# A change to a kernel

A Trainium2 kernel in Tile. Each change is traced through the code before it is run; then its result is given, and at the end why.

## The inputs

From the reference program:

~~~python
D_MODEL = 1024
BATCH = 1
SEQ = 512
DEPTH = 1
PLE_DIM = 256
RMS_EPS = 1e-6
ROPE_THETA = 10000.0
RET_HEADS = 8
RET_DK = D_MODEL // RET_HEADS
RET_DV = 2 * RET_DK
RET_CHUNK = 128
RET_QK_W = RET_HEADS * RET_DK
RET_V_W = RET_HEADS * RET_DV
NSA_HEADS = 16
NSA_GROUPS = 2
NSA_HPG = NSA_HEADS // NSA_GROUPS
NSA_DH = 64
NSA_Q_W = NSA_HEADS * NSA_DH
NSA_KV_W = NSA_GROUPS * NSA_DH
NSA_GATE_W = 3 * NSA_HEADS
CMP_LEN = 32
CMP_STRIDE = 16
CMP_HIDDEN = 256
SEL_BLOCK = 64
SEL_TOPN = 8
WINDOW = 512
NSA_QBLOCK = 64
FORCE_SCORE = 1e6
NEG_INF = -1e30
MLP_HIDDEN = 4 * D_MODEL
IN_SPLITS = [RET_QK_W, RET_QK_W, RET_V_W, RET_V_W, NSA_Q_W] + [NSA_KV_W] * 6 + [NSA_GATE_W]
D_IN = sum(IN_SPLITS)
kernel_name = "hybrid_retention_nsa_gated_block"
_drawn_inputs = setup_inputs
def setup_inputs(seed: int = 0) -> dict:
    key = jax.random.key(seed)
    ks = jax.random.split(key, 24)
    nrm = lambda k, shape, fan_in: jax.random.normal(k, shape, jnp.float32) * (fan_in ** -0.5)
    gain = lambda k, shape: 1.0 + 0.02 * jax.random.normal(k, shape, jnp.float32)
    L = DEPTH
    offs = jax.random.randint(ks[2], (BATCH, 1), 0, 1024, dtype=jnp.int32)
    return {
        "x": jax.random.normal(ks[0], (BATCH, SEQ, D_MODEL), jnp.float32),
        "p": jax.random.normal(ks[1], (DEPTH, BATCH, SEQ, PLE_DIM), jnp.float32),
        "positions": offs + jnp.arange(SEQ, dtype=jnp.int32)[None, :],
        "norm_mix_g": gain(ks[3], (L, D_MODEL)),
        "w_in": nrm(ks[4], (L, D_MODEL, D_IN), D_MODEL),
        "ret_gn_g": gain(ks[5], (L, RET_V_W)),
        "w_ret_o": nrm(ks[6], (L, RET_V_W, D_MODEL), RET_V_W),
        "cmp_pe_k": 0.1 * jax.random.normal(ks[7], (L, CMP_LEN, NSA_DH), jnp.float32),
        "cmp_k_w1": nrm(ks[8], (L, CMP_LEN * NSA_DH, CMP_HIDDEN), CMP_LEN * NSA_DH),
        "cmp_k_w2": nrm(ks[9], (L, CMP_HIDDEN, NSA_DH), CMP_HIDDEN),
        "cmp_pe_v": 0.1 * jax.random.normal(ks[10], (L, CMP_LEN, NSA_DH), jnp.float32),
        "cmp_v_w1": nrm(ks[11], (L, CMP_LEN * NSA_DH, CMP_HIDDEN), CMP_LEN * NSA_DH),
        "cmp_v_w2": nrm(ks[12], (L, CMP_HIDDEN, NSA_DH), CMP_HIDDEN),
        "w_nsa_o": nrm(ks[13], (L, NSA_Q_W, D_MODEL), NSA_Q_W),
        "w_merge_gate": nrm(ks[14], (L, D_MODEL, 2 * D_MODEL), D_MODEL),
        "w_out": nrm(ks[15], (L, D_MODEL, D_MODEL), D_MODEL),
        "norm_mlp_g": gain(ks[16], (L, D_MODEL)),
        "w_mlp_up": nrm(ks[17], (L, D_MODEL, MLP_HIDDEN), D_MODEL),
        "w_mlp_down": nrm(ks[18], (L, MLP_HIDDEN, D_MODEL), MLP_HIDDEN),
        "norm_ple_g": gain(ks[19], (L, D_MODEL)),
        "w_ple_gate": nrm(ks[20], (L, D_MODEL, D_MODEL), D_MODEL),
        "w_ple_proj": nrm(ks[21], (L, PLE_DIM, D_MODEL), PLE_DIM),
        "norm_final_g": gain(ks[22], (D_MODEL,)),
    }
def setup_inputs(seed=0):
    import zlib
    import numpy as np
    out = dict(_drawn_inputs(seed))
    spreads = {}
    factors = {'norm_mix_g': 4.362,
     'ret_gn_g': 8.0,
     'cmp_pe_k': 22.559,
     'cmp_pe_v': 30.16,
     'norm_mlp_g': 12.611,
     'norm_ple_g': 200.0,
     'norm_final_g': 22.487,
     'w_ple_gate': 21.688,
     'p': 8.0,
     'w_ple_proj': 8.0}
    for name, (base, spread) in spreads.items():
        noise = np.random.default_rng([zlib.crc32(name.encode()), seed]).standard_normal(out[name].shape)
        drawn = base * np.exp(spread * noise) if base else spread * noise
        out[name] = __import__('jax').numpy.asarray(drawn.astype(out[name].dtype))
    for name, factor in factors.items():
        out[name] = (out[name] * factor).astype(out[name].dtype)
    return out
~~~

## The kernel

This version passes the check below. Parts that the changes do not touch are left out, as marked.

~~~python
from contextlib import ExitStack
import numpy as np
import concourse.bass as bass
import concourse.tile as tile
from concourse import mybir
F32 = mybir.dt.float32
F32R = mybir.dt.float32r
I32 = mybir.dt.int32
AF = mybir.ActivationFunctionType
ALU = mybir.AluOpType
AX = mybir.AxisListType
PSUM = bass.MemoryType.PSUM
P = 128
S = 512
D = 1024
KT = D // P
NH = 8
NQ = 4
# ... lines 19 to 27 left out
C_ID, C_CADD, C_C01 = 0, 128, 256
C_INVR, C_SGNR, C_INVN, C_SGNN = 288, 289, 291, 292
C_COLS = 294
G_MIX, G_MLP, G_PLE, G_GN = 0, 8, 16, 24
class Piece:
    def __init__(self, src, n=1024, width=512, keep=None, mark=0):
# ... lines 34 to 39 stand in the diff
        i = c0 // self.width
        c = slice(c0 - i * self.width, c1 - i * self.width)
        return self.hi[i][:, c], self.lo[i][:, c]
class Item:
    def __init__(self, cost, pe=None, post=None, parts=(), look=None, apart=False, eager=False):
        self.cost, self.pe, self.post, self.parts = cost, pe, post, tuple(parts)
        self.apart = apart
        self.eager = eager
        self.look = (4 - len(self.parts) if self.parts else 0) if look is None else look
def weave(a, b):
    ta, tb = sum(i.cost for i in a) or 1, sum(i.cost for i in b) or 1
    out, ca, cb = [], 0.0, 0.0
    a, b = list(a), list(b)
    while a or b:
        if not b or (a and ca / ta <= cb / tb):
            ca += a[0].cost
            out.append(a.pop(0))
        else:
            cb += b[0].cost
            out.append(b.pop(0))
    return out
class Op:
    def __init__(self, eng, cost, fn, deps=(), prio=0.0, take=(), give=()):
        self.eng, self.cost, self.fn, self.deps, self.prio = eng, cost, fn, [d for d in deps if d], prio
        self.take, self.give = tuple(take), tuple(give)
        self.end = None
def arrange(ops, rings):
    lag = {"pe": 0.2, "act": 0.15, "dve": 0.15, "pool": 0.15, "dma": 0.0}
    free = dict.fromkeys(lag, 0.0)
    ring = {tag: [] for tag in rings}
    slot, out = {}, []
# ... lines 71 to 93 left out
        op.end = free[op.eng] = t + op.cost
# ... lines 95 to 104 left out
def _layer_kernel(ctx, tc, a, out):
    nc = tc.nc
    pe, act, dve, pool, sp = nc.tensor, nc.scalar, nc.vector, nc.gpsimd, nc.sync
    ctx.enter_context(tc.manual_schedule())
    open_pools = {}
    P_ = {}
    def open_(name, **kw):
        g = tc.tile_pool(name=name, reuse_waits="tile", **kw)
        P_[name] = g.__enter__()
        open_pools[name] = g
        return P_[name]
    def close(*names):
        for n in names:
            open_pools.pop(n).__exit__(None, None, None)
    const = open_("const", bufs=1)
    wp = open_("wp", bufs=2)
    sm = open_("sm", bufs=2)
    dram = open_("dram", bufs=1, space=bass.MemoryType.DRAM)
    psp = open_("psp", bufs=1, space=PSUM)
    def bank(tag, shape=(P, S)):
        return psp.tile(list(shape), F32, tag=tag, name="ps_" + tag, bufs={"s": 2, "t": 2}.get(tag, 1))
    psp.tile([P, 2 * S], F32, tag="s", name="ps_s", bufs=2)
    order, pieces_ = [], []
    deferred = []
    done, issued = set(), [0]
    def issue(p):
# ... lines 131 to 142 stand in the diff
        if p.keep:
            return P_[p.keep].tile([P, c.stop - c.start], F32R, name=f"{tag}_{p.keep}_{p.mark}_{i}")
        return wp.tile([P, c.stop - c.start], F32R, tag=tag, name=tag, bufs=4)
    def split_part(p, i, low=True, eng=dve):
        if not p.width and p.keep:
            return
# ... lines 149 to 151 left out
        c = slice(i * p.width, min((i + 1) * p.width, p.n))
        if i not in p.hi:
            p.hi[i] = part_tile(p, i, c, "hi")
            act.activation(p.hi[i], p.raw[:, c], AF.Copy)
        if low and i not in p.lo:
            p.lo[i] = part_tile(p, i, c, "lo")
            eng.tensor_tensor(p.lo[i], p.raw[:, c], p.hi[i].bitcast(F32), op=ALU.subtract)
            if c.stop == p.n and not p.keep:
                used(p)
    def used(p):
        done.add(p)
        while issued[0] < len(pieces_) and (issued[0] < 3 or pieces_[issued[0] - 3] in done):
            issue(pieces_[issued[0]])
    def defer(fn):
        deferred.append(fn)
    def run(items):
        for it in items:
            order.extend(it.parts)
        for p, _ in order:
            if p not in pieces_ and not p.keep:
                pieces_.append(p)
        n = 0
        for it in items:
            for _ in it.parts:
                if not it.apart:
                    split(n)
                n += 1
            if it.pe:
                it.pe()
            for p, _ in it.parts:
                if not p.width and not p.keep:
                    used(p)
            if it.post and it.eager:
                it.post()
            ahead, j = it.look, n
            while ahead and j < len(order) and (order[j][0].raw is not None or order[j][0].keep):
                ahead -= bool(order[j][0].width)
                split(j, ahead > 0)
                j += 1
            if it.pe and it.cost > 0.25:
                for fn in [deferred.pop(0) for _ in range(len(deferred))]:
# ... lines 193 to 202 stand in the diff
        mats = [(pieces[(k + off) // 8], (k + off) % 8 * P, k) for k in range(nk)]
        its, seen = [], set()
        for part in np.array_split(np.arange(nk), nsub):
            mine = [mats[i] for i in part]
            new = []
            for p, c, _ in mine:
                for q in p.parts(c, c + P):
                    if q not in seen:
                        seen.add(q)
                        new.append(q)
            def go(mine=mine):
                if "ps" not in st:
                    st["ps"] = bank(tag)
                x = get()
                for p, c, k in mine:
                    mm3(st["ps"], *p.cols(c, c + P), *x[k], k == 0, k == nk - 1)
            fin = (lambda: post(st["ps"])) if part[-1] == nk - 1 else None
            its.append(Item(0.65 * len(mine), go, fin, new))
        return its
# ... lines 222 to 242 left out
    def parts(pool_, t, tag, name, late=False, **kw):
        hi = pool_.tile(list(t.shape), F32R, tag=tag + "h", name=name + "h", **kw)
        lo = pool_.tile(list(t.shape), F32R, tag=tag + "l", name=name + "l", **kw)
        act.activation(hi, t, AF.Copy)
        low = lambda: dve.tensor_tensor(lo, t, hi.bitcast(F32), op=ALU.subtract)
        if late:
            defer(low)
        else:
            low()
        return hi, lo
    T = {"blk": {}}
    cst = const.tile([P, C_COLS], F32, name="cst")
    gains = const.tile([P, 40], F32, name="gains")
    ident = cst[:, C_ID : C_ID + P]
    ident_r = const.tile([P, P], F32R, name="ident_r")
    mask_r = const.tile([P, 256], F32R, name="mask_r")
    ones = const.tile([P, 2], F32, name="ones")
# ... lines 260 to 268 stand in the diff
            T["ss"] = ps
        def after():
            v = sm.tile([P, NQ], F32, tag=tag + "v", name="v")
# ... lines 272 to 280 stand in the diff
    items = []
    add = items.append
    def tables():
        H = S // 2
        def angles():
            ang, kk, kh = T["tb"] = [*(P_["n1"].tile([P, S], F32, name=f"tb{i}") for i in range(2)), P_["nx"].tile([P, S], F32, tag="nr1", name="tb2")]
            dve.tensor_copy(kk[:, 0:H], T["pos_i"])
            for i, ci in enumerate((C_INVN, C_INVR)):
                dve.tensor_scalar_mul(ang[:, i * H : (i + 1) * H], kk[:, 0:H], cst[:, ci : ci + 1])
            dve.tensor_scalar(kk, ang, float(1.0 / (2 * np.pi)), MAGIC, op0=ALU.mult, op1=ALU.add)
            dve.tensor_scalar_add(kk, kk, -MAGIC)
        def turns_():
# ... lines 293 to 295 left out
            dve.tensor_tensor(kk, kk, kh, op=ALU.subtract)
        folds = [(c, x) for c in (TWO_PI_1, TWO_PI_2, TWO_PI_3) for x in (2, 1)]
        def folded(last):
            ang, kk, kh = T["tb"]
            for c, x in folds[3 * last : 3 * last + 3]:
                dve.scalar_tensor_tensor(ang, T["tb"][x], -c, ang, op0=ALU.mult, op1=ALU.add)
            if last:
                dve.tensor_scalar(ang, ang, -3.1415925, 3.1415925, op0=ALU.max, op1=ALU.min)
                act.activation(kk, ang, AF.Abs)
        def ends(n, name, cs, o):
            ang, kk, _ = T["tb"]
            s_ = slice(n * H, n * H + H)
# ... lines 308 to 323 left out
    def start():
# ... lines 325 to 334 left out
        nx = open_("nx", bufs=1, side="right")
# ... lines 336 to 357 left out
        T["acc"] = ap.tile([P, S], F32, name="acc")
# ... lines 359 to 363 left out
    def square_x(k):
        sq = T["acc"] if k == 0 else P_["a0"].tile([P, S], F32, tag="sq", name="sq", bufs=2)
        act.activation(sq, T["xT"][:, k, :], AF.Square)
        if k:
            dve.tensor_tensor(T["acc"], T["acc"], sq, op=ALU.add)
    add(Item(0, start))
    for nh in range(2):
        for t in range(NQ):
            def go(nh=nh, t=t):
                w = w_pp[nh]
                T["pp"] = bank("dvss"[t])
                q = slice(t * P, (t + 1) * P)
                for k in range(2):
                    mm3(T["pp"], T["p"][k][0][:, q], T["p"][k][1][:, q], *w.cols(k * S, (k + 1) * S), k == 0, k == 1)
            def post(nh=nh, t=t):
# ... lines 379 to 385 left out
                    dve.tensor_scalar_mul(sb, T["pp"], 0.5)
# ... lines 387 to 391 left out
            if (nh, t) == (0, 3):
                bc = over_partitions("n0", lambda: T["rb"])
# ... lines 394 to 408 left out
    def rope_nsa(ps, scale=1.0, add=True):
        t1 = P_["nx"].tile([P, S], F32, tag="nr1", name="nr1")
        t2 = P_["nx"].tile([P, S], F32, tag="nr2", name="nr2")
# ... lines 412 to 416 left out
        pool.tensor_tensor(t1, t1, t2, op=ALU.add)
# ... lines 418 to 427 left out
    for k in range(KT):
        add(Item(0, None, lambda k=k: make_h(k + 2) if k + 2 <= KT else None))
        def go(k=k):
            if k == 0:
                T["nv"] = [bank(x, (P, NV)) for x in ("d", "v", "s", "s")]
            w = w_nv[k // 3].cols(k % 3 * NV, (k % 3 + 1) * NV)
            for t in range(NQ):
                q = slice(t * P, (t + 1) * P)
                mm3(T["nv"][t], T["h"][k][0][:, q], T["h"][k][1][:, q], *w, k == 0, k == KT - 1)
        add(Item(1.5, go, post_nv if k == KT - 1 else None, w_nv[k // 3].parts(k % 3 * NV, (k % 3 + 1) * NV) if k > 1 else (), 2))
    def cmp_start():
        n1 = open_("n1", bufs=1)
# ... lines 440 to 454 left out
        p.raw = T["o_ret"][:, 2 * c : 2 * c + 2, :].rearrange("p a b -> p (a b)")
# ... lines 456 to 473 left out
    def post_kc(ps):
        t1 = rope_nsa(ps)
# ... lines 476 to 482 left out
        def post(ps):
            t1 = rope_nsa(ps, 0.125)
            defer(lambda: take(t1))
# ... lines 486 to 501 left out
    def compress(i):
        w1 = w_cmp[i]
        st = {}
        its = []
        for c2 in range(2):
            def go(c2=c2):
                if c2 == 0:
                    st["pc"] = bank("st"[i])
                for c in (2 * c2, 2 * c2 + 1):
                    for j in range(4):
                        jj = 4 * c + j
                        r0 = 64 * (j % 2)
                        pe.matmul(st["pc"][r0 : r0 + 62, 0:256], T["blk"][i][:, jj, 0:62], w1[c].raw[:, j * 256 : (j + 1) * 256], start=jj < 2, stop=jj >= 14)
# ... lines 515 to 523 left out
                dve.tensor_tensor(pc[0:62], pc[0:62], st["pc"][0:62, 0:256], op=ALU.add)
                pc = pc[0:62]
                sq = st["sq"] = n1.tile([64, 256], F32, tag="gl1", name="gl1")
# ... lines 527 to 530 left out
        def gelu():
            sq = st["sq"]
# ... lines 533 to 578 left out
    def rope_ret(h, which):
        def post(ps):
            rw = P_["rw"]
            t1 = rw.tile([P, S], F32, tag="t1", name="rope1")
            t2 = rw.tile([P, S], F32, tag="t2", name="rope2")
            cos, sin = T["cos_r"], T["sin_r"]
            dve.tensor_tensor(t1, ps, cos, op=ALU.mult)
            dve.tensor_tensor(t2[0:64], ps[64:128], sin[64:128], op=ALU.mult)
            dve.tensor_tensor(t2[64:128], ps[0:64], sin[0:64], op=ALU.mult)
            dve.tensor_tensor(t1, t1, t2, op=ALU.add)
            R[h][which] = parts(rw, t1, "r" + which, "r" + which, late=True)
        return post
    def head_dense(h):
        its = []
# ... lines 593 to 595 left out
        for e in range(2):
            def post_g(ps, e=e):
                th = P_["rw"].tile([P, S], F32, tag="t3", name="th")
# ... lines 599 to 613 left out
        for k2 in range(4):
            def go(k2=k2):
                if k2 == 0:
                    R[h]["pv"] = [bank("d", (P, 2, 256)), bank("v", (P, 2, 256))]
                if k2 == 2:
                    R[h]["dec"] = P_["rw"].tile([P, S], F32, tag="dec", name="dec")
                    sp.dma_start(R[h]["dec"], a["decay"][h])
                for t in range(NQ):
                    q = slice(t * P, (t + 1) * P)
                    for k in (2 * k2, 2 * k2 + 1):
                        w = wv[k // 4].cols(k % 4 * 256, (k % 4 + 1) * 256)
                        mm3(R[h]["pv"][t // 2][:, t % 2, :], T["h"][k][0][:, q], T["h"][k][1][:, q], *w, k == 0 and t % 2 == 0, k == KT - 1 and t % 2 == 1)
# ... lines 626 to 629 left out
    def head_core(h):
        r = R[h]
        r["in"] = []
        its = []
        def inner(m2):
            def go():
                r["pi"] = [bank("t"), bank("t")]
                for i in range(2):
                    mb = 2 * m2 + i
                    c = slice(mb * P, (mb + 1) * P)
                    (qh, ql), (kh, kl) = r["q"], r["k"]
                    mm3(r["pi"][i][:, : S - mb * P], kh[:, c], kl[:, c], qh[:, mb * P :], ql[:, mb * P :], True, True)
            def post():
                for i in range(2):
                    mb = 2 * m2 + i
                    n = S - mb * P
                    t = P_["rw"].tile([P, S], F32, tag="t4", name="inn", bufs=2)
                    dve.tensor_tensor(t[:, :n], r["pi"][i][:, :n], r["dec"][:, :n], op=ALU.mult)
                    r["in"].append(parts(P_["rw"], t[:, :n], f"in{mb}", "in", late=True))
            return Item(0.8, go, post)
        its += [inner(0), inner(1)]
        def go():
            po = r["po"] = bank("s", (P, NQ, 256))
            vh, vl = r["v"]
            for nb in range(NQ):
                for mb in range(nb + 1):
                    ih, il = r["in"][mb]
                    c = slice((nb - mb) * P, (nb - mb + 1) * P)
                    mm3(po[:, nb, :], ih[:, c], il[:, c], vh[:, mb, :], vl[:, mb, :], mb == 0, mb == nb)
        def post():
# ... lines 660 to 669 left out
            on = r["on"] = P_["rw"].tile([P, NQ, 256], F32, tag="on", name="on")
# ... lines 671 to 691 left out
        its.append(Item(0.9, turn, gated, eager=h == NH - 1))
        return its
    def ret_out(pr):
        its = []
        for n2 in range(KT // 2):
            p = Piece(a["w_ret_o"][pr, n2])
            for i in range(2):
                n = 2 * n2 + i
                def post(ps, n=n):
                    o = T["o_ret"][:, n, :]
                    if pr == 0:
                        act.activation(o, ps, AF.Copy)
                    else:
                        dve.tensor_tensor(o, ps, o, op=ALU.add)
                its += dense("dv"[i], [p], (lambda: R[2 * pr]["ret"] + R[2 * pr + 1]["ret"], 4), post, 1, off=4 * i)
        return its
    def mixed(dense_items, core_items, at=(2, 4, 5, 8)):
        o, core, n = [], dict(zip(at, core_items)), 0
        for it in dense_items:
            o.append(it)
            if it.cost > 2:
                n += 1
                if n in core:
                    o.append(core.pop(n))
        return o + list(core.values())
    d0 = head_dense(0)
    sil0, g0, v0, qk0 = d0[0], d0[1:5], d0[5:9], d0[9:13]
    c1, c0 = compress(1), compress(0)
    tb = table_items
    block_items = lambda i: [Item(0, None, lambda g=g: blocks(i, (g,))) for g in range(2)]
    b1, b0 = block_items(1), block_items(0)
# ... lines 723 to 730 stand in the diff
        if h % 2 == 0:
            items += ret_out(h // 2 - 1)
    q_cat = [None] * 4
    def q_rope(quad, pr, ps):
        st = {}
        def turn():
            st["t"], st["t2"] = rope_nsa(ps(), add=False)
        def both():
            pool.tensor_tensor(st["t"], st["t"], st["t2"], op=ALU.add)
        def hi():
            if pr == 0:
                q_cat[quad] = P_["q"].tile([P, 4, S], F32R, tag="q", name="qcat")
            for o in range(2):
                r_ = slice(64 * o, 64 * o + 64)
                act.activation(q_cat[quad][r_, 2 * pr + o, :], st["t"][r_], AF.Copy)
        def lo():
            for o in range(2):
                r_ = slice(64 * o, 64 * o + 64)
                o_ = slice(64 * (1 - o), 64 * (1 - o) + 64)
                qc = q_cat[quad][:, 2 * pr + o, :]
                pool.tensor_tensor(qc[o_], st["t"][r_], qc[r_].bitcast(F32), op=ALU.subtract)
        return turn, both, hi, lo
    def q_items(i, tag):
        def post(ps):
            turn, both, hi, lo = q_rope(i // 2, i % 2, lambda: ps)
            turn()
            both()
            defer(lambda: (hi(), lo()))
# ... lines 759 to 763 left out
    def att_start():
        close("rt")
        nf = open_("nf", bufs=1, side="right")
# ... lines 767 to 772 left out
    class Unit:
        def __init__(self, quad, qt):
            self.quad, self.qt, self.g = quad, qt, quad // 2
            self.qs = slice(qt * P, (qt + 1) * P)
            self.nk = (qt + 1) * P
            self.blocks = [(kb, br) for kb in range(qt + 1) for br in range(2)]
            if qt == 3:
                self.spans, self.base = [(0, 512, 32), (512, 1024, 544)], 0
            else:
                self.spans, self.base = [(224, 512, 0)] + ([(512, 512 + 256 * qt, 288)] if qt else []), 256
            self.t, self.pt = {}, {}
# ... lines 784 to 845 left out
        def scale(self, i):
# ... lines 847 to 888 left out
        def ops(self, index, q_ready, before):
# ... lines 890 to 895 left out
            cols = sum(hi - lo for lo, hi, _ in self.spans)
            tag = f"pr{qt}"
            s, mx, ex = [], [], []
            for j in range(4):
                first = j == 0
# ... lines 901 to 909 left out
            scale = [op("pool", 1.0, lambda i=i: self.scale(i), [gated]) for i in range(nb)]
# ... lines 911 to 913 left out
            last = op("pe", 0.22, self.out_c, [lc], take=["v"], give=[("pch", hc)])
            first, t = last, tc_
            for i in range(nb):
# ... lines 917 to 919 left out
                last = op("pe", 0.43, lambda i=i: self.out(i), [lo, last], give=[("pth", hi), ("ptl", lo)])
# ... lines 921 to 923 left out
    def fill_ops(p, prio, post):
# ... lines 925 to 929 left out
        raw = op("dma", 3.5, None, take=["raw"])
# ... lines 931 to 934 left out
        last = None
        for k, it in enumerate(dense("d", [p], hs, lambda ps: st.update(ps=ps), 8)):
            i = k // 4
            last = op("pe", 0.65, it, [los[i], last], take=["d"] * (k == 0), give=[("hi", his[i]), ("lo", los[i])] * (k % 4 == 3))
            if k == 0:
                first = last
        post(op, lambda: st["ps"], last, first)
        return out
    def gate_ret(n, prio):
        o = lambda: T["o_ret"][:, n, :]
        def post(op, ps, last, first):
            th = op("act", 0.48, lambda: act.activation(ps(), ps(), AF.Tanh, scale=0.5), [last])
            op("dve", 0.66, lambda: dve.scalar_tensor_tensor(o(), ps(), 1.0, o(), op0=ALU.add, op1=ALU.mult), [th], give=[("d", first)])
        return fill_ops(Piece(a["w_merge_gate"][n]), prio, post)
    th = {}
    def gate_nsa(n, prio):
        def tanh(ps):
            th[n] = P_["th"].tile([P, S], F32, tag="th", name="th")
            act.activation(th[n], ps(), AF.Tanh, scale=0.5)
        def post(op, ps, last, first):
            op("act", 0.48, lambda: tanh(ps), [last], give=[("d", first)])
# ... lines 956 to 958 left out
    def q_fill(i, prio):
        quad, pr = i // 2, i % 2
        def post(op, ps, last, first):
            rope, both, hi, lo = q_rope(quad, pr, ps)
            r = op("dve", 2.0, rope, [last], take=["nr"], give=[("d", first)])
            x = op("pool", 1.25, both, [r])
            h = op("act", 1.04, hi, [x], take=["q"] * (pr == 0))
            if pr == 0:
                q_taken[quad] = h
            q_done[quad].append(op("pool", 2.46, lo, [h], give=[("nr", r)]))
        return fill_ops(Piece(a["w_nsa"][4 + i]), prio, post)
    units = [Unit(quad, qt) for quad in range(4) for qt in (0, 3, 2, 1)]
    fill = [gate_ret(n, at) for n, at in enumerate((6.5, 18, 7.5, 18, 11, 1.5, 15.5, 1))]
    fill += [gate_nsa(n, at) for n, at in enumerate((15, 10, -2))]
    fill += [q_fill(4 + n, at) for n, at in enumerate((-1.5, 4.5, 4.5, 8.5))]
    for quad in (0, 1):
        q_taken[quad] = Op("dma", 0.0, None, take=["q"])
    ops = [q_taken[0], q_taken[1]] + sum(fill, [])
    scored, turned = {}, None
    for i, u in enumerate(units):
# ... lines 979 to 981 left out
    for quad, s_ in scored.items():
        ops.append(Op("dma", 0.0, None, s_, give=[("q", q_taken[quad])]))
    rings = {"s": 2, "t": 2, "v": 1, "d": 1, "pth": 2, "ptl": 2, "pch": 1, "ol": 1, "raw": 3, "hi": 4, "lo": 4, "nr": 1, "q": 2}
    rings.update({f"pr{qt}": 1 for qt in range(NQ)})
    ops = arrange(ops, rings)
    for i, op in enumerate(ops):
        if isinstance(op.fn, Item):
            op.fn.apart, op.fn.look, op.fn.cost = True, 0, 0
            add(op.fn)
        elif op.fn:
            add(Item(0, op.fn))
        if i == len(ops) - 12:
            add(Item(0, look=2))
    ms = []
# ... lines 996 to 1003 stand in the diff
    def next_bank():
        turn_[0] += 1
        return BANKS[turn_[0] % len(BANKS)]
    add(Item(0, merge_start))
    def nsa_parts(quad):
        for p in range(2):
            T["nsa_p"].append(parts(P_["np"], T["nsa"][quad][:, p, :], f"n{quad}{p}", "np"))
    def gate_items(n):
        def post(ps):
            th[n] = P_["mw"].tile([P, S], F32, tag="th", name="th", bufs=3 + 2)
            act.activation(th[n], ps, AF.Tanh, scale=0.5)
        return dense(next_bank(), [Piece(a["w_merge_gate"][8 + n])], hs, post)
    def merge_items(n):
        def post_m(ps):
            t = P_["mw"].tile([P, S], F32, tag="t", name="mt")
            dve.scalar_tensor_tensor(t, th[n], 1.0, ps, op0=ALU.add, op1=ALU.mult)
            dve.tensor_tensor(t, t, T["o_ret"][:, n, :], op=ALU.add)
            hi = P_["mp"].tile([P, S], F32R, name=f"m_hi{n}")
            lo = P_["mp"].tile([P, S], F32R, name=f"m_lo{n}")
            act.activation(hi, t, AF.Copy, scale=0.5)
            dve.scalar_tensor_tensor(lo, t, 0.5, hi.bitcast(F32), op0=ALU.mult, op1=ALU.subtract)
            ms.append((hi, lo))
        return dense(next_bank(), [Piece(a["w_nsa_o"][n])], (lambda: T["nsa_p"], KT), post_m)
    for q, it in enumerate(gate_items(3) + gate_items(3 + 1)):
        items += [it, Item(0, None, lambda q=q: nsa_parts(q))]
    for n in range(KT):
        items += merge_items(n)
# ... lines 1031 to 1049 stand in the diff
        else:
            sq = P_["ew"].tile([P, S], F32, tag="sq", name="sq")
            act.activation(sq, x, AF.Square)
            dve.tensor_tensor(T[acc], T[acc], sq, op=ALU.add)
    for n in range(KT):
        def load_x(n=n):
            T["xs", n] = P_["ew"].tile([P, S], F32, tag="xs", name="xs")
# ... lines 1057 to 1114 stand in the diff
    def turn_x(t, f2):
        f = slice(f2 * S, (f2 + 1) * S)
        def go():
# ... lines 1118 to 1138 stand in the diff
            act.activation(sq[:, : c1 - c0], x(), AF.Square, accum_out=T["ss2"][:, t, col : col + 1])
            if gained_:
                pool.tensor_tensor(x(), x(), T["gf"][:, f], op=ALU.mult)
        return gate_, take, square
    def deliver(t, cols):
        st = {}
        def factors():
            ss = T["ss2"][:, t, :]
            v = sm.tile([P, 1], F32, tag="fv", name="fv")
            dve.tensor_scalar(v, ss[:, 0:1], 1.0 / D, EPS, op0=ALU.mult, op1=ALU.add)
            for c in range(1, cols):
                dve.scalar_tensor_tensor(v, ss[:, c : c + 1], 1.0 / D, v, op0=ALU.mult, op1=ALU.add)
            st["r"] = rsqrt(v, 1, "fn")
        def scaled():
# ... lines 1153 to 1166 stand in the diff
    def ple(nh, t, k, ps, c0=0, c1=S):
        kk = k % 2
        w = w_pg[nh][k // 2].cols(kk * S + c0, kk * S + c1)
        mm3(ps[:, : c1 - c0], T["gx"][k][0][:, t * P : (t + 1) * P], T["gx"][k][1][:, t * P : (t + 1) * P], *w, k == 0, k == KT - 1)
    first = []
    for k in range(KT):
        for t in range(NQ):
            def go(k=k, t=t):
                if k == t == 0:
                    for i, x in enumerate(("d", "v", "s", "s")):
                        pw[0, i] = bank(x)
                ple(0, t, k, pw[0, t])
            first.append(Item(0.65, go, None, [(w_pg[0][k // 2], k % 2)] if t == 0 else ()))
            if k > 1 and t % 2:
                first.append(Item(0.0, None, lambda i=2 * (k - 2) + t // 2: split_part(w_pg[1][i // 2], i % 2, True, pool)) if 2 * (k - 2) + t // 2 < 8 else Item(0))
    turns = [turn_x(t, f2) for f2 in range(2) for t in range(NQ)]
    items += weave(first[:16], turns[:4])
    items += [token_rstd(("acc2",), "n2"), Item(0, None, rhalf)]
    items += weave(first[16:], turns[4:])
    behind = []
    f_ = [finish(t, 0, S, lambda t=t: pw[0, t], 0) for t in range(NQ)]
    behind.append(f_[0][0])
# ... lines 1189 to 1192 left out
    for t in range(NQ):
        for c0, c1 in ([(0, S)] if t < NQ - 1 else [(0, S // 2), (S // 2, S)]):
            for k2 in range(4):
                def go(t=t, c0=c0, c1=c1, k2=k2):
                    if k2 == 0:
                        pw[1, t, c0] = bank(next(banks))
                    for k in (2 * k2, 2 * k2 + 1):
                        ple(1, t, k, pw[1, t, c0], c0, c1)
# ... lines 1201 to 1245 left out
def layout(x, p, positions, norm_mix_g, w_in, ret_gn_g, w_ret_o, cmp_pe_k, cmp_k_w1, cmp_k_w2, cmp_pe_v, cmp_v_w1, cmp_v_w2,
# ... lines 1247 to 1249 left out
    col = np.cumsum([0, 1024, 1024, 2048, 2048, 1024] + [128] * 6 + [48])
# ... lines 1251 to 1254 left out
    def cols(v):
        return v.reshape(-1, P).T
# ... lines 1257 to 1285 left out
        "w_mlp_up": _tiles(w_mlp_up[0])[0],
# ... lines 1287 to 1304 left out
~~~

## The check

Each version is built for the chip and then run in the instruction-level simulator with its race detector on. The run must end, and the outputs must be finite and agree with the reference within bounds. A version can fail by a data race, a semaphore race, a deadlock, NaN or inf, wrong values, a read of memory that it has not written, or a refusal by the build. The simulator fills memory that was never written with NaN and refuses most reads of bytes that still belong to an earlier tile. Tile gives a tile its slot at its first write; tiles of one tag take their slots in the order in which the code first writes them, while other ready work may be reordered; a deadlock over slots is found when the kernel is built. The race detector takes semaphore waits and drains, with what follows from them, as order. Queue order serves between TensorE's matmuls and transposes, except in the row-tile case below; on another engine it does not order a compute instruction's write after an earlier compute instruction's read, whatever the distance. It also counts as data races, when nothing orders them, two engines on one PSUM bank and 32-partition quadrant, reads included; two matmuls from different row tiles of one tiling mode into one bank and quadrant; and two Pool instructions in which different Q7 cores both read or both write the same 16 partitions, the cores being counted from each operand's start partition. A wait on an engine's compute instruction covers its earlier compute instructions. Most reads of SBUF or PSUM bytes last written under another tensor's name are refused, padding included.

## Change 1, to the kernel above

~~~diff
--- before.py
+++ after.py
@@ -34,6 +34,13 @@
         self.src, self.n, self.width = src, n, width
         self.keep, self.mark = keep, mark
         self.raw, self.hi, self.lo = None, {}, {}
+    def load(self, sp):
+        if isinstance(self.src, list):
+            for i, x in enumerate(self.src):
+                w = self.n // len(self.src)
+                sp.dma_start(self.raw[:, i * w : (i + 1) * w], x)
+        else:
+            sp.dma_start(self.raw, self.src)
     def parts(self, c0=0, c1=None):
         return [(self, i) for i in range(c0 // self.width, -(-(c1 or self.n) // self.width))] if self.width else [(self, 0)]
     def cols(self, c0, c1):
@@ -131,12 +138,12 @@
         if p.keep:
             if p.raw is None:
                 p.raw = P_[p.keep].tile([P, p.n], F32, name=f"raw_{p.keep}_{p.mark}")
-                sp.dma_start(p.raw, p.src)
+                p.load(sp)
         elif p.raw is None:
             assert pieces_[issued[0]] is p
             issued[0] += 1
             p.raw = wp.tile([P, p.n], F32, tag="raw", name="raw", bufs=3)
-            sp.dma_start(p.raw, p.src)
+            p.load(sp)
     def split(n, low=True, eng=dve):
         split_part(*order[n], low, eng)
     def part_tile(p, i, c, tag):
@@ -193,10 +200,10 @@
                     fn()
             if it.post and not it.eager:
                 it.post()
-    def mm3(ps, sh, sl, mh, ml, first, last):
-        pe.matmul(ps, sh, mh, start=first, stop=False)
-        pe.matmul(ps, sh, ml, start=False, stop=False)
-        pe.matmul(ps, sl, mh, start=False, stop=last)
+    def mm3(ps, sh, sl, mh, ml, first, last, again=False):
+        pe.matmul(ps, sh, mh, start=first, stop=False, skip_group_check=again)
+        pe.matmul(ps, sh, ml, start=False, stop=False, skip_group_check=again)
+        pe.matmul(ps, sl, mh, start=False, stop=last, skip_group_check=again)
     def dense(tag, pieces, xs, post, nsub=2, off=0):
         st = {}
         get, nk = xs
@@ -260,9 +267,17 @@
     half_pi = const.tile([P, 1], F32, name="half_pi")
     gate = const.tile([P, NQ, 48], F32, name="gate")
     pp_dram = dram.tile([P, NQ, D], F32, name="pp_dram")
-    def token_rstd(accs, tag):
+    w_up = a["w_mlp_up"].rearrange("(q i) k (j c) -> i j q k c", i=2, j=2)
+    sums = {x: dram.tile([16, P, S], F32, name=f"sum_{x}") for x in ("s1", "s2", "s3", "s4")}
+    def sum_steps(q):
+        d = {x: t[q].rearrange("q k c -> (q k) c") for x, t in sums.items()}
+        w = lambda i, j: w_up[i, j, q]
+        t = {x: t[q] for x, t in sums.items()}
+        todo = [("s1", w(1, 1), False), ("s3", w(0, 0), False), ("s1", w(1, 0), True), ("s3", w(1, 0), True), ("s2", w(0, 0), False), ("s2", t["s1"], True), ("s4", w(0, 1), False), ("s4", t["s2"], True)]
+        return [lambda x=x, src=src, add_=add_: pool.dma_start(t[x], src, **(dict(accum_op=ALU.add, max_dma_last_dim=4 * S) if add_ else {})) for x, src, add_ in todo]
+    def token_rstd(accs, tag, where="t"):
         def sums():
-            ps = bank("t")
+            ps = bank(where)
             for t in range(NQ):
                 for i, acc in enumerate(accs):
                     pe.matmul(ps[:, 2 * t : 2 * t + 2], T[acc][:, t * P : (t + 1) * P], ones[:, 0:2], start=i == 0, stop=i == len(accs) - 1)
@@ -272,9 +287,9 @@
             dve.tensor_scalar(v, T["ss"][:, 0 : 2 * NQ].rearrange("p (t o) -> p t o", o=2)[:, :, 0], 1.0 / D, EPS, op0=ALU.mult, op1=ALU.add)
             T[tag] = rsqrt(v, NQ, tag)
         return Item(0.3, sums, after)
-    def over_partitions(tag, dst):
+    def over_partitions(tag, dst, where="t"):
         def go():
-            T["bc"] = bank("t")
+            T["bc"] = bank(where)
             for t in range(NQ):
                 pe.matmul(T["bc"][:, t * P : (t + 1) * P], T[tag][:, t : t + 1].broadcast_to([P, P]), ident, start=True, stop=True)
         return Item(0.9, go, lambda: act.activation(dst(), T["bc"], AF.Copy))
@@ -723,8 +738,17 @@
     items += [vc[0], tb[0], vc[1], Item(0, lambda: close("a0")), Item(0, ret_start), tb[1], v0[0], tb[2], v0[1], tb[3], v0[2], tb[4], b1[0]]
     items += [v0[3], tb[5], b1[1], Item(0, None, round_consts), kc[0], tb[6], kc[1], tb[7], ks[0], c1[0], ks[1], kw[0], c1[1], kw[1], c1[2], b0[0]]
     items += [sil0, g0[0], b0[1], g0[1], c1[3], g0[2], c0[0], g0[3], c1[4], c0[1], qk0[0], c0[2], qk0[1], c0[3], qk0[2], qk0[3], c0[4]]
+    folds_ = sum((sum_steps(slice(i, i + 2)) for i in range(0, 16, 2)), [])
+    def among(its, steps):
+        o, n = [], 0
+        for i, it in enumerate(its):
+            o.append(it)
+            while n < len(steps) * (i + 1) // len(its):
+                o.append(Item(0, None, steps[n]))
+                n += 1
+        return o
     for h in range(1, NH):
-        its = mixed(head_dense(h), head_core(h - 1))
+        its = among(mixed(head_dense(h), head_core(h - 1)), folds_[64 * (h - 1) // 7 : 64 * h // 7])
         if h == 1:
             its.append(Item(0, lambda: close("n1")))
         items += its
@@ -996,8 +1020,8 @@
     def merge_start():
         close("aw", "q", "kv")
         T["nsa_p"] = []
+        open_("mp", bufs=1)
         open_("np", bufs=1)
-        open_("mp", bufs=1, side="right")
         open_("mw", bufs=2, side="right")
     BANKS = ("d", "v", "t", "t", "s", "s")
     turn_ = [2]
@@ -1031,19 +1055,65 @@
         if n + 3 + 2 < KT:
             items += gate_items(n + 3 + 2)
     def out_start():
-        close("mw", "np", "oret")
-        xp = open_("xp", bufs=1)
+        close("mw", "np", "th", "nf", "nx", "h")
+        xp = open_("xp", bufs=1, side="right")
         T["x1"] = [xp.tile([P, S], F32, name=f"x1_{n}") for n in range(KT)]
-        T["gx"] = [(xp.tile([P, S], F32R, name=f"gx_hi{n}"), xp.tile([P, S], F32R, name=f"gx_lo{n}")) for n in range(KT)]
-        T["rb1"] = xp.tile([P, S], F32, name="rb1")
-        open_("ew", bufs=2)
+        T["rb2"] = xp.tile([P, S], F32, name="rb2")
+        T["gt"] = {}
+        for k in range(KT // 2):
+            for i in range(4):
+                T["gt"][i, k] = [xp.tile([P, S], F32R, tag=f"gt{x}{i}{k}", name="gt") for x in "hl"]
+        T["gf32"] = {}
+        open_("gp", bufs=1)
+        open_("ew", bufs=2, side="right")
     add(Item(0, out_start))
-    def gained(n, g, acc):
-        hi, lo = T["gx"][n]
+    SEVEN = ("x00", "x10", "x11", "t1", "t2", "t3", "t4")
+    def seventh(x, k):
+        i = SEVEN.index(x)
+        hi, lo = T["gt"][i // 2, k]
+        c = slice(i % 2 * (S // 2), i % 2 * (S // 2) + S // 2)
+        return hi[:, c], lo[:, c]
+    def taken(x, k, v, sign=1.0):
+        hi, lo = seventh(x, k)
+        act.activation(hi, v, AF.Copy, scale=sign)
+        if sign == 1.0:
+            defer(lambda: dve.tensor_tensor(lo, v, hi.bitcast(F32), op=ALU.subtract))
+        else:
+            defer(lambda: dve.scalar_tensor_tensor(lo, v, sign, hi.bitcast(F32), op0=ALU.mult, op1=ALU.subtract))
+    def combined(n, g):
         x = T["x1"][n]
-        gc = gains[:, g + n : g + n + 1]
-        act.activation(hi, x, AF.Copy, scale=gc)
-        dve.scalar_tensor_tensor(lo, x, gc, hi.bitcast(F32), op0=ALU.mult, op1=ALU.subtract)
+        H = S // 2
+        k = n % 4
+        if n < 4:
+            t = T["gf32"][k] = P_["gp"].tile([P, S], F32, name=f"gf{k}")
+            act.activation(t, x, AF.Copy, scale=gains[:, g + n : g + n + 1])
+            taken("x00", k, t[:, :H])
+            def differ():
+                d = T["gd", k] = P_["gp"].tile([P, H], F32, name=f"gd{k}")
+                dve.tensor_tensor(d, t[:, :H], t[:, H:], op=ALU.subtract)
+                taken("t1", k, d)
+            differ()
+            return
+        t = P_["ew"].tile([P, S], F32, tag="t1", name="gf")
+        act.activation(t, x, AF.Copy, scale=gains[:, g + n : g + n + 1])
+        t0, d = T["gf32"][k], T["gd", k]
+        taken("x10", k, t[:, :H])
+        taken("x11", k, t[:, H:])
+        dve.tensor_tensor(d, d, t[:, H:], op=ALU.add)
+        taken("t2", k, d, -1.0)
+        dve.tensor_tensor(t0[:, H:], t[:, H:], t0[:, H:], op=ALU.subtract)
+        taken("t3", k, t0[:, H:])
+        dve.tensor_tensor(t0[:, :H], d, t[:, :H], op=ALU.subtract)
+        taken("t4", k, t0[:, :H])
+    def gained(n, g, acc, seven=False):
+        x = T["x1"][n]
+        if seven:
+            combined(n, g)
+        else:
+            hi, lo = T["gx"][n]
+            gc = gains[:, g + n : g + n + 1]
+            act.activation(hi, x, AF.Copy, scale=gc)
+            dve.scalar_tensor_tensor(lo, x, gc, hi.bitcast(F32), op0=ALU.mult, op1=ALU.subtract)
         if n == 0:
             T[acc] = P_["ew"].tile([P, S], F32, tag="acc", name="acc")
             act.activation(T[acc], x, AF.Square)
@@ -1057,58 +1127,112 @@
             sp.dma_start(T["xs", n], a["xT"][:, n, :])
         def post_x(ps, n=n):
             dve.tensor_tensor(T["x1"][n], ps, T["xs", n], op=ALU.add)
-            gained(n, G_MLP, "acc1")
+            gained(n, G_MLP, "acc1", True)
         add(Item(0, load_x))
         items += dense(next_bank(), [Piece(a["w_out"][n])], (lambda: ms, KT), post_x)
-    gxs = (lambda: T["gx"], KT)
     hid = {}
-    def up(hf, i):
-        def post(ps):
-            t = P_["ew"].tile([P, S], F32, tag="t1", name="relu")
-            dve.scalar_tensor_tensor(t, ps, 0.0, T["rb1"], op0=ALU.max, op1=ALU.mult)
-            hi = P_["hid"].tile([P, S], F32R, tag=f"hh{i}", name="hh")
-            lo = P_["hid"].tile([P, S], F32R, tag=f"hl{i}", name="hl")
-            act.activation(hi, t, AF.Square)
-            dve.tensor_tensor(t, t, t, op=ALU.mult)
-            dve.tensor_tensor(lo, t, hi.bitcast(F32), op=ALU.subtract)
-            hid[hf, i] = hi, lo
-        return dense(("d", "v", "s", "s")[i % 4], [Piece(a["w_mlp_up"][16 * hf + i])], gxs, post)
+    H = S // 2
+    class UpPair:
+        def __init__(self, q):
+            self.q = q
+            self.w = {"m1": w_up[0, 0, q], "m2": w_up[0, 1, q], "p4": w_up[1, 1, q], "p5": sums["s1"][q], "p6": sums["s2"][q], "p7": sums["s3"][q], "p3": sums["s4"][q]}
+        def product(self, name, piece, col):
+            ps_, x, first = {"p5": ("b", "t1", True), "m1": ("a", "x00", True), "m2": ("c", "x10", True), "p6": ("a", "t2", False), "p3": ("b", "x11", False),
+                             "p7": ("a", "t3", False), "p4": ("a", "t4", False)}[name]
+            def go():
+                if first:
+                    tag = {"a": "dv"[self.q % 2], "b": "t", "c": "s"}[ps_]
+                    setattr(self, ps_, bank(tag, (P, H)))
+                ps = getattr(self, ps_)
+                for k in range(4):
+                    mm3(ps, *piece.cols(col + k * P, col + k * P + P), *seventh(x, k), first and k == 0, k == 3, not first)
+            return Item(1.4, go, getattr(self, "after_" + name, None), piece.parts(col, col + S))
+        def after_p5(self):
+            self.s5 = P_["ew"].tile([P, H], F32, tag="sq", name="s5")
+            act.activation(self.s5, self.b, AF.Copy)
+        def after_m1(self):
+            self.s = P_["ew"].tile([P, S], F32, tag="xs", name="s12")
+            act.activation(self.s[:, :H], self.a, AF.Copy)
+        def after_m2(self):
+            self.r0 = P_["ew"].tile([P, S], F32, tag="t1", name="r0")
+            dve.tensor_tensor(self.r0[:, :H], self.c, self.s[:, :H], op=ALU.add)
+        def after_p6(self):
+            act.activation(self.s[:, H:], self.a, AF.Copy)
+        def after_p3(self):
+            dve.tensor_tensor(self.r0[:, H:], self.b, self.s[:, H:], op=ALU.add)
+            self.squares(0, self.r0)
+        def after_p7(self):
+            self.r1 = P_["ew"].tile([P, S], F32, tag="acc", name="r1")
+            dve.tensor_tensor(self.r1[:, H:], self.a, self.s5, op=ALU.add)
+        def after_p4(self):
+            dve.tensor_copy(self.r1[:, :H], self.a)
+            self.squares(1, self.r1)
+        def squares(self, i, t):
+            n = 2 * (self.q % 8) + i
+            hi = P_["hid"].tile([P, S], F32R, tag=f"hh{n}", name="hh")
+            lo = P_["hid"].tile([P, S], F32R, tag=f"hl{n}", name="hl")
+            dve.scalar_tensor_tensor(t, t, 0.0, t, op0=ALU.min if i else ALU.max, op1=ALU.mult)
+            act.activation(hi, t, AF.Copy)
+            defer(lambda: dve.tensor_tensor(lo, t, hi.bitcast(F32), op=ALU.subtract))
+            hid[self.q // 8, n] = hi, lo
+    def ups(hf):
+        qs = [UpPair(8 * hf + i) for i in range(8)]
+        order_ = [("p5", 0), ("m1", 0), ("p5", 1), ("m1", 1), ("m2", 0)]
+        for i in range(6):
+            order_ += [("p6", i)] + [("m1", i + 1)] * (i > 0) + [("p3", i), ("p7", i), ("p5", i + 2), ("m2", i + 1), ("p4", i)]
+        order_ += [("p6", 6), ("m1", 7), ("p3", 6), ("m2", 7), ("p7", 6), ("p6", 7), ("p4", 6), ("p7", 7), ("p3", 7), ("p4", 7)]
+        assert len(order_) == 56
+        out_ = []
+        for i in range(0, 56, 2):
+            pc = Piece([qs[q].w[x] for x, q in order_[i : i + 2]])
+            out_ += [qs[q].product(x, pc, c * S) for c, (x, q) in enumerate(order_[i : i + 2])]
+        return out_
     def down(hf, n):
         def post(ps):
             x = T["x1"][n]
-            dve.tensor_tensor(x, ps, x, op=ALU.add)
+            t = P_["ew"].tile([P, S], F32, tag="t1", name="dn")
+            dve.tensor_tensor(t, ps, T["rb2"], op=ALU.mult)
+            dve.tensor_tensor(x, x, t, op=ALU.add)
             if hf == 1:
+                if n == 0:
+                    T["gx"] = [tuple(P_["xp"].tile([P, S], F32R, tag=f"gt{x}{i % 4}{i // 4}", name="gx") for x in "hl") for i in range(KT)]
                 gained(n, G_PLE, "acc2")
         ps_ = [Piece(a["w_mlp_down"][hf, n, c]) for c in range(2)]
         return dense(("d", "v", "s", "s")[n % 4], ps_, (lambda: [hid[hf, i] for i in range(16)], 16), post, 4)
-    bc = over_partitions("n1", lambda: T["rb1"])
-    ups = [up(0, i) for i in range(16)]
-    posts = []
-    for u in ups[:2]:
-        posts.append(u[-1].post)
-        u[-1].post = None
+    def over_squared():
+        it = over_partitions("n1", lambda: T["rb2"], "s")
+        it.post = lambda: act.activation(T["rb2"], T["bc"], AF.Square)
+        return it
     def mlp_start():
-        close("mp", "th", "nf", "nx", "h")
-        fp = open_("fp", bufs=1, side="right")
-        T["ppf"] = fp.tile([P, NQ, D], F32, name="pp")
+        close("gp", "mp", "oret")
+        fp = open_("fp", bufs=1)
         T["gf"] = fp.tile([P, D], F32, name="gf")
-        T["x2t"] = fp.tile([P, NQ, D], F32, name="x2t")
         T["ss2"] = fp.tile([P, NQ, 3], F32, name="ss2")
-        open_("hid", bufs=1, side="right")
+        open_("hid", bufs=1)
     def load_pp():
-        sp.dma_start(T["ppf"], pp_dram)
+        xp = P_["xp"]
+        free = [f"gt{x}{i}{k}" for k in (2, 3) for i in range(4) for x in "hl"]
+        T["x2"] = [xp.tile([P, S], F32R, tag=free[i], name="x2t").bitcast(F32) for i in range(8)]
+        T["pp8"] = [xp.tile([P, S], F32R, tag=free[8 + i], name="ppx").bitcast(F32) for i in range(8)]
+        for i in range(8):
+            sp.dma_start(T["pp8"][i], pp_dram[:, i // 2, i % 2 * S : i % 2 * S + S])
         sp.dma_start(T["gf"], a["norm_final_g"].broadcast_to([P, D]))
+    def x2(t, c0, c1):
+        i = c0 // S
+        return T["x2"][2 * t + i][:, c0 - i * S : c1 - i * S]
+    def pp(t, c0, c1):
+        i = c0 // S
+        return T["pp8"][2 * t + i][:, c0 - i * S : c1 - i * S]
     add(Item(0, mlp_start))
-    items += ups[0] + [token_rstd(("acc1",), "n1")] + ups[1]
-    items += [bc, ups[2][0], Item(0, None, posts[0]), ups[2][1], ups[3][0], Item(0, None, posts[1]), ups[3][1]]
-    items += sum(ups[4:], [])
+    u0 = ups(0)
+    items += u0[:8] + [token_rstd(("acc1",), "n1", "s")] + u0[8:16] + [over_squared()] + u0[16:]
     items += sum((down(0, n) for n in range(KT)), [])
-    add(Item(0, load_pp))
-    items += sum((up(1, i) for i in range(16)), [])
-    items += sum((down(1, n) for n in range(KT)), [])
+    items += ups(1)
+    dn = [down(1, n) for n in range(KT)]
+    items += dn[0] + [Item(0, load_pp)] + sum(dn[1:], [])
     def ple_start():
         close("hid")
-        open_("fw", bufs=1, side="right")
+        open_("fw", bufs=1)
         for p in w_pg[1]:
             issue(p)
     add(Item(0, ple_start))
@@ -1118,21 +1242,21 @@
             T["xt"] = bank("t")
             for k in range(4):
                 pe.transpose(T["xt"][:, k * P : (k + 1) * P], T["x1"][4 * f2 + k][:, t * P : (t + 1) * P], ident)
-        return Item(0.44, go, lambda: dve.tensor_tensor(T["x2t"][:, t, f], T["xt"], T["ppf"][:, t, f], op=ALU.add))
+        return Item(0.44, go, lambda: dve.tensor_tensor(x2(t, f.start, f.stop), T["xt"], pp(t, f.start, f.stop), op=ALU.add))
     def rhalf():
         T["rh"] = sm.tile([P, NQ], F32, tag="rh", name="rh")
         dve.tensor_scalar_mul(T["rh"], T["n2"], 0.5)
     pw = {}
     def finish(t, c0, c1, ps, col, gained_=True):
         f = slice(c0, c1)
-        x = lambda: T["x2t"][:, t, f]
+        x = lambda: x2(t, c0, c1)
         st = {}
         def gate_():
             st["th"] = P_["ew"].tile([P, S], F32, tag="t1", name="pth")
             act.activation(st["th"][:, : c1 - c0], ps(), AF.Tanh, scale=T["rh"][:, t : t + 1])
         def take():
             th = st["th"][:, : c1 - c0]
-            dve.tensor_tensor(th, th, T["ppf"][:, t, f], op=ALU.mult)
+            dve.tensor_tensor(th, th, pp(t, c0, c1), op=ALU.mult)
             dve.tensor_tensor(x(), x(), th, op=ALU.add)
         def square():
             sq = P_["ew"].tile([P, S], F32, tag="sq", name="sq")
@@ -1153,14 +1277,14 @@
             r = st["r"]
             o = P_["fw"].tile([P, D], F32, tag="o", name="o", bufs=4)
             rows = slice(t * P, (t + 1) * P)
-            act.activation(o[:, 0:S], T["x2t"][:, t, 0:S], AF.Copy, scale=r[:, 0:1])
+            act.activation(o[:, 0:S], x2(t, 0, S), AF.Copy, scale=r[:, 0:1])
             (act if cols == 3 else sp).dma_start(out[rows, 0:S], o[:, 0:S])
             if cols == 3:
                 c = S + S // 2
-                dve.tensor_scalar_mul(o[:, S:c], T["x2t"][:, t, S:c], r[:, 0:1])
-                dve.scalar_tensor_tensor(o[:, c:], T["x2t"][:, t, c:], r[:, 0:1], T["gf"][:, c:], op0=ALU.mult, op1=ALU.mult)
+                dve.tensor_scalar_mul(o[:, S:c], x2(t, S, c), r[:, 0:1])
+                dve.scalar_tensor_tensor(o[:, c:], x2(t, c, D), r[:, 0:1], T["gf"][:, c:], op0=ALU.mult, op1=ALU.mult)
             else:
-                dve.tensor_scalar_mul(o[:, S:], T["x2t"][:, t, S:], r[:, 0:1])
+                dve.tensor_scalar_mul(o[:, S:], x2(t, S, D), r[:, 0:1])
             sp.dma_start(out[rows, S:], o[:, S:])
         return factors, scaled
     w_pg = [[Piece(a["w_ple_gate"][nh, c], keep="fw" if nh else None, mark=c) for c in range(4)] for nh in range(2)]
~~~

### Trace

1. The hunks in order.
 - `Piece.load` fills `raw` with one DMA, or one per element of a list source.
 - `mm3` gains `again`, passed as `skip_group_check`.
 - `w_up` views `w_mlp_up` as [i, j, q, k, c]. `sums` adds four DRAM tiles [16, 128, 512], and `sum_steps` builds Pool DMAs into them.
 - `token_rstd` and `over_partitions` take a bank tag.
 - `among` places 64 DMA steps in heads 1 to 7.
 - `mp` moves to the left side, below `np`.
 - `out_start` closes more pools and opens `xp`, `gp`, `ew`. `combined` writes the seven operands into `gt`.
 - `UpPair` and `ups` replace `up`. `down` applies `rb2`, and `gx` reuses `gt` tags.
 - `mlp_start` closes `gp`, `mp`, `oret`. `x2`/`pp` live in `gt` slots.

2. Weight sums. Tile 2q+i is output block i, and column half j is contraction half j. The steps give s1 = w11+w10, s3 = w00+w10, s2 = w00+s1, s4 = w01+s2. Each accumulate follows a plain copy into the same slice, so no unwritten byte is read. All are issued from `pool`, and the Trainium skill's DMA page allows accumulation only there. It also warns that an accumulate must wait for earlier accesses to its bytes. Both ends are a Tile tile or a kernel input, and Tile tracks that order. Head 1 gets `folds_[0:9]` and head 7 ends at 64, so every slice is issued before the up pieces load.

3. Activations. For n=0: t = gain·x, x00 = t[:, :256], d = x00−x01, so t1 = x00−x01. For n=4: d becomes x00−x01+x11, t2 = −d, t3 = x11−x01, t4 = d−x10. Do the in-place updates spoil a deferred low part? At n=0 the lows of x00 and t1 are deferred. They are emitted after the next item costing above 0.25, a `w_out` product for n=1, long before n=4 changes `d` and `t0`. In n=4 each buffer is taken only after its last change there.

4. Algebra. `a` holds m1 = w00·x00. After p6 it is w00·x00 + (w00+w10+w11)(−x00+x01−x11). After p7 the product (w00+w10)(x11−x01) is added, leaving −w10·x00 − w11·(x00−x01+x11) + w10·x11. Adding p4 = w11·(x00−x01+x11−x10), and checking the x11 terms (−w00−w10−w11+w00+w10+w11 = 0), leaves −w10·x00 − w11·x10, the negated odd tile, first token half.
 For r1's second half, after p7 plus p5 = (w10+w11)(x00−x01): the x00 terms cancel and −w10·x01 − w11·x11 remains. (The interim "+ w10·x11" above was a slip: after p7 the x11 coefficient is −w11 alone.)
 Row 0: m1+m2 is w00·x00+w01·x10. The second half, `a` after p6 + p5 + p3, is w00·x01 − (w00+w10+w11)x11 + (w01+w00+w10+w11)x11 = w00·x01 + w01·x11. Right.
 `op0=ALU.min if i else ALU.max`, times t, gives relu squared for either sign. The norm factor moves out squared as `rb2`.

5. PSUM groups. m1 starts only at k=0. p6, p7, p4 run with start False after ACT and DVE reads. The PSUM page says a first_mm matmul clears the bits, over its bank, and permits a synchronised mid-group read. `a` alternates between "d" and "v", each one bank. m1 of q=2 comes at i=1, after p4 of q=0; m1 of q=7 follows p4 of q=5. `b` is in "t" with two slots: p5 of i+2 follows p3 of i. `c` in "s" is read at once, as are `ss` and `bc`. No foreign start falls in a live bank.

6. `ew` rings of two. `s` ("xs"): m1 of i+1 comes before p3 of i, so two are live, and s(i−1) ended at p3 of i−1. `s5` ("sq"): p7 of i precedes p5 of i+2. `r0` ("t1"): m2 of i+1 follows p3 of i. `r1` shares "acc" with `acc1`: `u0[:8]` ends with p7 of q=0, taking the second slot; the rstd then reads `acc1`; only p7 of q=1 takes its slot. No cycle here.

7. Weight pieces. The 56 products make 28 pieces of two 512-wide parts. `parts(col, col + S)` gives one part each, look is 3, and with the current part that fills four "hi" slots. `used(p)` fires on part 1, as before.

8. Low parts of `hid`. They are deferred one product. p4 of q=7 leaves n=15's low until after the first `down` item, which covers k=0..3; n=15 is read in the fourth. Written in time.

9. `gp` closing. n=7's lows are deferred in its post, after that item's flush. The next item is `Item(0, mlp_start)`, whose cost 0 flushes nothing, and it closes `gp`. The lows of t2, t3, t4 for k=3 then read `d` and `t0` after the first p5. Are those bytes overwritten by then? From the base of `oret`: oret 16 KiB, mp 32, then gp; gf3 begins at 57 KiB and gd3 at 59. In the new layout fp is about 4 KiB, so `hid` tile 26 or so, n=13, covers them, first written around q=6. Its ACT write takes `t` from a DVE instruction later than those reads, and a wait on an engine's compute instruction covers its earlier compute instructions; its DVE low needs that ACT result. So the data are intact and the later write is ordered. Whether the builder refuses a read from a closed pool is not shown by the printed lines. The matmuls that need these lows, t2 onward, come after the flush.

10. Space. xp 16+2+64 = 82, ew 16, fp 4, hid 64: 166 KiB. Before: 50+16+36+64 = 166. No growth in that phase. At out time oret 16, mp 32, gp 12, xp 82, ew 16 is 158 KiB, less. Left closes are np, then gp, mp, oret in stack order; right closes are mw, th, nf, nx, h.

11. Reused `gt`. `gx` takes k=0,1 tags at `down(1, 0)`, after all of `ups(1)`. `load_pp` takes the sixteen k=2,3 tags after `dn[0]`, eight for `x2` and eight for `pp8`. Each is written before read: `pp8` by DMA, `x2` by `turn_x`. `x2(t, c, D)` with c=768 gives i=1, slice 256:512. Correct.

12. Weighing. Algebra, rings, banks and space all close. The riskiest access is step 9's late read of `gp`; the ordering through `act.activation(hi, t, AF.Copy)` into `hid` covers the bytes, leaving only a possible refusal of a closed pool's tile. The forecast is a pass.

Verdict before the run: it passes the check (chance of passing: 66 in 100).

### Result

The version passed the check.

## Why change 1 passed

A near version deadlocked:

~~~text
DeadlockException: Deadlock detected!
Tile ps_d_8911 (needed by I-8912, InstMatmult from kernel.py::204) is waiting for a slot of tag 'd' of pool 'psp' (bufs=1); all of that tag's slots are held by ps_d_8728.
Tile raw_8966 (needed by I-8967, InstDMACopy from kernel.py::41) is waiting for a slot of tag 'raw' (without tag= or offset=, a tile's tag is its name) of pool 'wp' (bufs=3); all of that tag's slots are held by raw_8824, raw_8865, raw_8926.
If the tiles on a line above must be live at the same time, raise bufs= for their tag or give some of them another tag.
  line 1428, in kernel: with tile.TileContext(nc) as tc:
~~~

From that version to this one (the hunks that bear on the fault; 5 others are left out):

~~~diff
--- before.py
+++ after.py
@@ -288,7 +288,7 @@
             T[tag] = rsqrt(v, NQ, tag)
         return Item(0.3, sums, after)
-    def over_partitions(tag, dst):
+    def over_partitions(tag, dst, where="t"):
         def go():
-            T["bc"] = bank("t")
+            T["bc"] = bank(where)
             for t in range(NQ):
                 pe.matmul(T["bc"][:, t * P : (t + 1) * P], T[tag][:, t : t + 1].broadcast_to([P, P]), ident, start=True, stop=True)
@@ -1179,10 +1178,8 @@
     def ups(hf):
         qs = [UpPair(8 * hf + i) for i in range(8)]
-        order_ = [("p5", 0), ("m1", 0), ("p5", 1), ("m1", 1)]
-        for i in range(8):
-            order_ += [("m2", i), ("p6", i)] + [("p4", i - 1)] * (i > 0) + [("p3", i), ("p7", i)]
-            if i + 2 < 8:
-                order_ += [("p5", i + 2), ("m1", i + 2)]
-        order_.append(("p4", 7))
+        order_ = [("p5", 0), ("m1", 0), ("p5", 1), ("m1", 1), ("m2", 0)]
+        for i in range(6):
+            order_ += [("p6", i)] + [("m1", i + 1)] * (i > 0) + [("p3", i), ("p7", i), ("p5", i + 2), ("m2", i + 1), ("p4", i)]
+        order_ += [("p6", 6), ("m1", 7), ("p3", 6), ("m2", 7), ("p7", 6), ("p6", 7), ("p4", 6), ("p7", 7), ("p3", 7), ("p4", 7)]
         assert len(order_) == 56
         out_ = []
@@ -1204,5 +1201,5 @@
         return dense(("d", "v", "s", "s")[n % 4], ps_, (lambda: [hid[hf, i] for i in range(16)], 16), post, 4)
     def over_squared():
-        it = over_partitions("n1", lambda: T["rb2"])
+        it = over_partitions("n1", lambda: T["rb2"], "s")
         it.post = lambda: act.activation(T["rb2"], T["bc"], AF.Square)
         return it
~~~

The easiest place to break is bank "d", which has one slot. `tag = {"a": "dv"[self.q % 2], "b": "t", "c": "s"}[ps_]` gives the accumulator `a` of pairs 0 and 2 the same bank, and `a` lives from m1 through p6 and p7 to p4.

In the near version p5 2 and m1 2 ended the first trip, while `[("p4", i - 1)] * (i > 0)` came a trip later. Counted out, m1 2 was product 10 and p4 0 product 13. The matmul of m1 2 needed a slot that only the later p4 0 could free. That fits "Tile ps_d_8911 ... held by ps_d_8728". The pairing with pairs 2 and 0 is likely, since the message names no product. The raw line likely follows: a stalled PE releases no weight piece.

Now p4 0 is product 11 and m1 2 product 13, by `("m2", i + 1), ("p4", i)]` and then `[("m1", i + 1)] * (i > 0)`.

A second trap, not run: after 16 products the `b` of pairs 2 and 3 fill both "t" slots, so `bc` there would stall too. `over_partitions("n1", lambda: T["rb2"], "s")` avoids it.

The deciding rule, that a tile waits until its tag's holder is finished, comes from the message. The fixed issue order likely comes from `tc.manual_schedule()` and the item list; no printed line says what that call does.

On a chip. No chip run of this version is shown, and a pass in the simulator leaves that open.

The trace in hindsight. The forecast was right. Step 5 decided it: "m1 of q=2 comes at i=1, after p4 of q=0" recounts as products 13 and 11, and m1 7 does follow p4 5.

Step 4 holds one false expression, "+ w10·x11": after p7 the w10 terms leave only −w10·x00. The step corrects this itself, and its four final products recompute correctly. The ring order of step 6 and the sums of step 10 (82, 166, 158 KiB) also recount.

Step 9's addresses and step 10's close order rest partly on left-out pool openings. Step 9's open doubt, late reads from the closed `gp`, is settled for the builder and simulator by the pass.

To carry over. When interleaved accumulations share single-slot PSUM tags, write out the product order and check that each new first product comes after the last product of the previous holder of that bank. Count as well any helper that borrows a bank between them.
